# Computing the x projection of the SSD branch directly in column layout, with a broadcast row of the token norms in place of row scaling and PE transposes

A Trainium2 kernel in raw Bass, reviewed for correctness before it was run.

## The reference

~~~python
import math
import jax, jax.numpy as jnp
from jax import lax
import numpy as np
D_MODEL = 2048
BATCH = 1
SEQ = 256
DEPTH = 1
SSM_EXPAND = 2
SSM_D_INNER = SSM_EXPAND * D_MODEL
SSM_HEAD_DIM = 64
SSM_HEADS = SSM_D_INNER // SSM_HEAD_DIM
SSM_GROUPS = 8
SSM_HEADS_PER_GROUP = SSM_HEADS // SSM_GROUPS
SSM_STATE = 128
SSM_CONV = 4
SSM_CHUNK = 256
SSM_CONV_CH = SSM_D_INNER + 2 * SSM_GROUPS * SSM_STATE
ATT_HEAD_DIM = 64
ATT_HEADS = D_MODEL // (2 * ATT_HEAD_DIM)
ATT_QK = 2 * ATT_HEADS * ATT_HEAD_DIM
ATT_V = ATT_HEADS * 2 * ATT_HEAD_DIM
Q_BLOCK = 128
ROPE_THETA = 10000.0
FFN_HIDDEN = (((8 * D_MODEL + 2) // 3 + 255) // 256) * 256
IN_SIZES = (SSM_D_INNER, SSM_CONV_CH, SSM_HEADS, ATT_QK, ATT_QK, ATT_V, D_MODEL, D_MODEL)
IN_TOTAL = sum(IN_SIZES)
NORM_EPS = 1e-6
SUBLN_EPS = 1e-5
kernel_name = "hybrid_gated_ssd_diffattn_swiglu"
def _in_splits():
    out, acc = [], 0
    for n in IN_SIZES[:-1]:
        acc += n
        out.append(acc)
    return out
def rms_norm(x, w, eps):
    xf = x.astype(jnp.float32)
    y = xf * lax.rsqrt(jnp.mean(xf * xf, axis=-1, keepdims=True) + eps)
    return (y * w.astype(jnp.float32)).astype(x.dtype)
def rotary(x, positions):
    half = x.shape[-1] // 2
    inv_freq = ROPE_THETA ** (-jnp.arange(half, dtype=jnp.float32) / half)
    ang = positions.astype(jnp.float32)[:, None] * inv_freq[None, :]
    cos = jnp.cos(ang)[None, :, None, :]
    sin = jnp.sin(ang)[None, :, None, :]
    xf = x.astype(jnp.float32)
    x1, x2 = xf[..., :half], xf[..., half:]
    return jnp.concatenate([x1 * cos - x2 * sin, x2 * cos + x1 * sin], axis=-1).astype(x.dtype)
def causal_depthwise_conv(u, w, b):
    k = w.shape[0]
    out = lax.conv_general_dilated(
        u, w[:, None, :].astype(u.dtype), window_strides=(1,), padding=[(k - 1, 0)],
        dimension_numbers=('NWC', 'WIO', 'NWC'), feature_group_count=u.shape[-1])
    return out + b.astype(u.dtype)
def ssd_chunked(xs, dt, A, Bm, Cm):
    b, s, g, r, p = xs.shape
    n = Bm.shape[-1]
    l = SSM_CHUNK
    pad = (-s) % l
    xdt = xs.astype(jnp.float32) * dt[..., None]
    dA = dt * A
    Bf = Bm.astype(jnp.float32)
    Cf = Cm.astype(jnp.float32)
    if pad:
        xdt = jnp.pad(xdt, ((0, 0), (0, pad), (0, 0), (0, 0), (0, 0)))
        dA = jnp.pad(dA, ((0, 0), (0, pad), (0, 0), (0, 0)))
        Bf = jnp.pad(Bf, ((0, 0), (0, pad), (0, 0), (0, 0)))
        Cf = jnp.pad(Cf, ((0, 0), (0, pad), (0, 0), (0, 0)))
    c = (s + pad) // l
    xdt = xdt.reshape(b, c, l, g, r, p)
    Bc = Bf.reshape(b, c, l, g, n)
    Cc = Cf.reshape(b, c, l, g, n)
    a_cs = jnp.cumsum(jnp.transpose(dA.reshape(b, c, l, g, r), (0, 3, 4, 1, 2)), axis=-1)
    causal = jnp.tril(jnp.ones((l, l), dtype=bool))
    decay_in = jnp.exp(jnp.where(causal, a_cs[..., :, None] - a_cs[..., None, :], -jnp.inf))
    cb = jnp.einsum('bclgn,bcsgn->bgcls', Cc, Bc)
    y_diag = jnp.einsum('bgrcls,bcsgrp->bclgrp', cb[:, :, None] * decay_in, xdt)
    decay_to_end = jnp.transpose(jnp.exp(a_cs[..., -1:] - a_cs), (0, 3, 4, 1, 2))
    states = jnp.einsum('bclgn,bclgrp->bcgrpn', Bc, xdt * decay_to_end[..., None])
    a_tot = jnp.pad(a_cs[..., -1], ((0, 0), (0, 0), (0, 0), (1, 0)))
    t_cs = jnp.cumsum(a_tot, axis=-1)
    chunk_causal = jnp.tril(jnp.ones((c + 1, c + 1), dtype=bool))
    decay_chunk = jnp.exp(jnp.where(chunk_causal, t_cs[..., :, None] - t_cs[..., None, :], -jnp.inf))
    states = jnp.concatenate([jnp.zeros_like(states[:, :1]), states], axis=1)
    states_in = jnp.einsum('bgrzc,bcgrpn->bzgrpn', decay_chunk, states)[:, :-1]
    decay_from_start = jnp.transpose(jnp.exp(a_cs), (0, 3, 4, 1, 2))
    y_off = jnp.einsum('bclgn,bcgrpn->bclgrp', Cc, states_in) * decay_from_start[..., None]
    y = (y_diag + y_off).reshape(b, c * l, g, r, p)
    return y[:, :s]
def mamba2_branch(z, xbc, dt_raw, conv_w, conv_b, dt_bias, a_log, d_skip, norm_w):
    b, s, _ = z.shape
    G, R, P, N = SSM_GROUPS, SSM_HEADS_PER_GROUP, SSM_HEAD_DIM, SSM_STATE
    xbc = jax.nn.silu(causal_depthwise_conv(xbc, conv_w, conv_b))
    xs, Bm, Cm = jnp.split(xbc, [SSM_D_INNER, SSM_D_INNER + G * N], axis=-1)
    xs = xs.reshape(b, s, G, R, P)
    Bm = Bm.reshape(b, s, G, N)
    Cm = Cm.reshape(b, s, G, N)
    dt = jax.nn.softplus(dt_raw.astype(jnp.float32) + dt_bias.astype(jnp.float32)).reshape(b, s, G, R)
    A = -jnp.exp(a_log.astype(jnp.float32)).reshape(G, R)
    y = ssd_chunked(xs, dt, A, Bm, Cm)
    y = y + d_skip.astype(jnp.float32).reshape(G, R)[..., None] * xs.astype(jnp.float32)
    y = y.reshape(b, s, SSM_D_INNER) * jax.nn.silu(z.astype(jnp.float32))
    y = y.reshape(b, s, G, SSM_D_INNER // G)
    y = y * lax.rsqrt(jnp.mean(y * y, axis=-1, keepdims=True) + SUBLN_EPS)
    y = y.reshape(b, s, SSM_D_INNER) * norm_w.astype(jnp.float32)
    return y.astype(z.dtype)
def diff_attention(q, k, v, q_norm_w, k_norm_w, lq1, lk1, lq2, lk2, subln_w, lam_init):
    b, s, _ = q.shape
    H, Dh = ATT_HEADS, ATT_HEAD_DIM
    q = q.reshape(b, s, 2 * H, Dh)
    k = k.reshape(b, s, 2 * H, Dh)
    v = v.reshape(b, s, H, 2 * Dh).astype(jnp.float32)
    pos = jnp.arange(s, dtype=jnp.int32)
    q = rotary(rms_norm(q, q_norm_w, NORM_EPS), pos).astype(jnp.float32)
    k = rotary(rms_norm(k, k_norm_w, NORM_EPS), pos).astype(jnp.float32)
    f = lambda t: t.astype(jnp.float32)
    lam = jnp.exp(jnp.sum(f(lq1) * f(lk1))) - jnp.exp(jnp.sum(f(lq2) * f(lk2))) + lam_init
    scale = Dh ** -0.5
    outs = []
    for i in range(s // Q_BLOCK):
        q0 = i * Q_BLOCK
        kv = q0 + Q_BLOCK
        sc = jnp.einsum('bqhd,bkhd->bhqk', q[:, q0:kv], k[:, :kv]) * scale
        mask = jnp.arange(kv)[None, :] <= (q0 + jnp.arange(Q_BLOCK))[:, None]
        sc = jnp.where(mask, sc, -jnp.inf)
        pr = jax.nn.softmax(sc, axis=-1).reshape(b, H, 2, Q_BLOCK, kv)
        wts = pr[:, :, 0] - lam * pr[:, :, 1]
        outs.append(jnp.einsum('bhqk,bkhe->bqhe', wts, v[:, :kv]))
    o = jnp.concatenate(outs, axis=1)
    o = rms_norm(o, subln_w, SUBLN_EPS) * (1.0 - lam_init)
    return o.reshape(b, s, ATT_V).astype(q.dtype)
def setup_inputs(seed: int = 0) -> dict:
    key = jax.random.key(seed)
    ks = jax.random.split(key, 24)
    f32 = jnp.float32
    L = DEPTH
    def normal(k, shape, scale):
        return jax.random.normal(k, shape, f32) * scale
    dt0 = jnp.exp(jax.random.uniform(ks[5], (L, SSM_HEADS), f32, math.log(1e-3), math.log(1e-1)))
    return {
        'x': normal(ks[0], (BATCH, SEQ, D_MODEL), 1.0),
        'mix_norm_w': 1.0 + normal(ks[1], (L, D_MODEL), 0.02),
        'w_in': normal(ks[2], (L, D_MODEL, IN_TOTAL), D_MODEL ** -0.5),
        'conv_w': normal(ks[3], (L, SSM_CONV, SSM_CONV_CH), SSM_CONV ** -0.5),
        'conv_b': normal(ks[4], (L, SSM_CONV_CH), 0.02),
        'dt_bias': dt0 + jnp.log(-jnp.expm1(-dt0)),
        'a_log': jnp.log(jax.random.uniform(ks[6], (L, SSM_HEADS), f32, 1.0, 16.0)),
        'd_skip': 1.0 + normal(ks[7], (L, SSM_HEADS), 0.02),
        'ssm_norm_w': 1.0 + normal(ks[8], (L, SSM_D_INNER), 0.02),
        'w_ssm_proj': normal(ks[9], (L, SSM_D_INNER, D_MODEL), SSM_D_INNER ** -0.5),
        'q_norm_w': 1.0 + normal(ks[10], (L, ATT_HEAD_DIM), 0.02),
        'k_norm_w': 1.0 + normal(ks[11], (L, ATT_HEAD_DIM), 0.02),
        'lambda_q1': normal(ks[12], (L, ATT_HEAD_DIM), 0.1),
        'lambda_k1': normal(ks[13], (L, ATT_HEAD_DIM), 0.1),
        'lambda_q2': normal(ks[14], (L, ATT_HEAD_DIM), 0.1),
        'lambda_k2': normal(ks[15], (L, ATT_HEAD_DIM), 0.1),
        'subln_w': 1.0 + normal(ks[16], (L, 2 * ATT_HEAD_DIM), 0.02),
        'w_attn_proj': normal(ks[17], (L, ATT_V, D_MODEL), ATT_V ** -0.5),
        'w_out': normal(ks[18], (L, D_MODEL, D_MODEL), D_MODEL ** -0.5),
        'ffn_norm_w': 1.0 + normal(ks[19], (L, D_MODEL), 0.02),
        'w_ffn_gate': normal(ks[20], (L, D_MODEL, FFN_HIDDEN), D_MODEL ** -0.5),
        'w_ffn_up': normal(ks[21], (L, D_MODEL, FFN_HIDDEN), D_MODEL ** -0.5),
        'w_ffn_down': normal(ks[22], (L, FFN_HIDDEN, D_MODEL), FFN_HIDDEN ** -0.5),
    }
def reference(x, mix_norm_w, w_in, conv_w, conv_b, dt_bias, a_log, d_skip, ssm_norm_w, w_ssm_proj,
              q_norm_w, k_norm_w, lambda_q1, lambda_k1, lambda_q2, lambda_k2, subln_w, w_attn_proj,
              w_out, ffn_norm_w, w_ffn_gate, w_ffn_up, w_ffn_down):
    splits = _in_splits()
    for layer in range(DEPTH):
        lam_init = 0.8 - 0.6 * math.exp(-0.3 * layer)
        h = rms_norm(x, mix_norm_w[layer], NORM_EPS)
        proj = jnp.einsum('bsd,dn->bsn', h, w_in[layer])
        z, xbc, dt_raw, q, k, v, g_ssm, g_att = jnp.split(proj, splits, axis=-1)
        y_ssm = mamba2_branch(z, xbc, dt_raw, conv_w[layer], conv_b[layer], dt_bias[layer],
                              a_log[layer], d_skip[layer], ssm_norm_w[layer])
        y_att = diff_attention(q, k, v, q_norm_w[layer], k_norm_w[layer], lambda_q1[layer],
                               lambda_k1[layer], lambda_q2[layer], lambda_k2[layer],
                               subln_w[layer], lam_init)
        b_ssm = jnp.einsum('bse,ed->bsd', y_ssm, w_ssm_proj[layer])
        b_att = jnp.einsum('bse,ed->bsd', y_att, w_attn_proj[layer])
        merged = jax.nn.sigmoid(g_ssm) * b_ssm + jax.nn.sigmoid(g_att) * b_att
        x = x + jnp.einsum('bsd,de->bse', merged, w_out[layer]).astype(x.dtype)
        h = rms_norm(x, ffn_norm_w[layer], NORM_EPS)
        a = jax.nn.silu(jnp.einsum('bsd,df->bsf', h, w_ffn_gate[layer])) * jnp.einsum('bsd,df->bsf', h, w_ffn_up[layer])
        x = x + jnp.einsum('bsf,fd->bsd', a, w_ffn_down[layer]).astype(x.dtype)
    return x
_drawn_inputs = setup_inputs
def setup_inputs(seed=0):
    import zlib
    import numpy as np
    out = dict(_drawn_inputs(seed))
    spreads = {}
    factors = {'conv_b': 4.219,
     'd_skip': 8.0,
     'ssm_norm_w': 5.824,
     'q_norm_w': 6.723,
     'k_norm_w': 7.165,
     'lambda_q2': 8.0,
     'subln_w': 7.018,
     'ffn_norm_w': 4.587}
    for name, (base, spread) in spreads.items():
        noise = np.random.default_rng([zlib.crc32(name.encode()), seed]).standard_normal(out[name].shape)
        drawn = base * np.exp(spread * noise) if base else spread * noise
        out[name] = __import__('jax').numpy.asarray(drawn.astype(out[name].dtype))
    for name, factor in factors.items():
        out[name] = (out[name] * factor).astype(out[name].dtype)
    return out
~~~

## The kernel before

This version passed the check below.

Parts that the change does not touch are left out, as marked.

~~~python
from contextlib import ExitStack, contextmanager
import concourse.bass as bass
import numpy as np
from concourse import mybir
F32 = mybir.dt.float32
F32R = mybir.dt.float32r
BF16 = mybir.dt.bfloat16
ALU = mybir.AluOpType
ACT = mybir.ActivationFunctionType
AX = mybir.AxisListType.X
P = 128
T = 256
TT = T // P
D = 2048
KD = D // P
DI = 2 * D
KI = DI // P
HS = 64
HP = 64
G = 8
HG = HS // G
NS = 128
TAPS = 4
XBC = DI + 2 * G * NS
NA = 16
DH = 64
STARTED = 2
FF = 5632
KF = FF // P
CW = 512
CT = CW // P
UK = 2
RING = 4
LEAD = 4
UPC = KD // UK
WARM_START, WARM_TILE, WARM_UNIT = 8, 12, 0
H_STEPS = ((4, 5), (6,), (7,), (), (), (), (), ())
H_UNITS = ((2, 3), (4, 5), (6,), (7,), (), (), (), ())
X_PIECES = ((0, 1), (1, 2), (2, 4), (4, 6), (6, 8))
FFN_SEVENS = (0, 1)
FFN_PLAIN = 2
FFN_HEAD = ("G0", "G1", "U0", "U1", "G2", "G3", "U2", "U3",
            "g0", "P1A", "g1", "P5A", "g2", "P6A", "g3", "P1B", "P7A", "u0", "P6B", "u1", "P7B", "u2", "P5B", "u3")
FFN_PAIR = ("P2A", "P2B", "g0", "P4A", "g1", "P1A", "P4B", "g2", "P5A", "P1B", "P6A", "g3", "P7A",
            "P3A", "u0", "P6B", "P3B", "u1", "P7B", "u2", "P5B", "u3")
FFN_TAIL = tuple(name for name in FFN_PAIR if name[:2] not in ("P1", "P5", "P6", "P7"))
FFN_DOWN = ("D0", "D1", "D2", "D3")
PRODUCTS = ("P1", "P2", "P3", "P5", "P7", "P6", "P4")
# ... lines 49 to 51 left out
PROJ_SETS = KI // (2 * UK)
PROJ_SEVENS = (2, 5)
OUT_SETS = KD // (2 * UK)
OUT_ORDER = (0, 2, 1, 3)
OUT_SEVEN = 1
OUT_FIRST = 2 * PROJ_SETS
SEVEN_AT = [g * PROJ_SETS + s for g in range(2) for s in PROJ_SEVENS] + [OUT_FIRST + q * OUT_SETS + OUT_ORDER.index(OUT_SEVEN) for q in range(2)]
MIXED = [(s, n) for s in range(OUT_FIRST + 2 * OUT_SETS) for n in range(len(PRODUCTS) if s in SEVEN_AT else 4)]
PROJ_GROUP = MIXED.index((PROJ_SETS, 0))
OUT_AT = 2 * PROJ_GROUP
MORE = len(SEVEN_AT) * (len(PRODUCTS) - 4)
V_SETS = KD // (2 * UK)
V_SEVEN = 1
V_ORDER = ((0, 2, 1, 3), (0, 1, 2, 3))
VALUES = [(q, at, n) for q in range(2) for at in range(V_SETS) for n in range(len(PRODUCTS) if V_ORDER[q][at] == V_SEVEN else 4)]
V_MORE = 2 * (len(PRODUCTS) - 4)
DOWN_SETS = KF // (2 * UK)
DOWN_ORDER = ((0, 1, 2, 3, 5, 4, 7, 8, 6, 9, 10), (0, 2, 1, 3, 4, 5, 7, 6, 8, 9, 10))
DOWN_SEVENS = ((2, 4, 6), (2, 4, 6))
DOWN_PRODUCTS = ("P1", "P3", "P5", "P2", "P7", "P6", "P4")
DOWN_SLOT = (0, 2, 0, 3, 1, 2, 3)
DOWN = [(g, s, n) for g in range(2) for s in DOWN_ORDER[g] for n in range(len(PRODUCTS) if s in DOWN_SEVENS[g] else 4)]
SUM_OF = {"P5": 1, "P7": 2, "P6": 3, "P4": 4}
FIRST_DOWN = 4 * DOWN_SETS + 3 * len(DOWN_SEVENS[0])
SEVENTH = [(g, s) for g in range(2) for s in DOWN_ORDER[g] if s in DOWN_SEVENS[g]]
COL_Z = 0
COL_X = DI
COL_BC = COL_X + DI
COL_DT = COL_X + XBC
COL_Q = COL_DT + HS
COL_K = COL_Q + D
COL_V = COL_K + D
COL_GS = COL_V + D
COL_GA = COL_GS + D
NORM_EPS = 1e-6
SUBLN_EPS = 1e-5
LAM_INIT = 0.8 - 0.6 * float(np.exp(-0.3 * 0))
MASKED = -1e30
MAX, SUM, INVERSE, RATIO, SQUARES, SCRATCH, RSTD, ATT_COLUMNS = 0, 4, 8, 12, 14, 16, 18, 32
C_ID, C_TRI, C_MASK_SL, C_MASK_QK, C_ROPE = 0, P, 2 * P, 3 * P, 4 * P
C_ALL = C_ROPE + TT * 2 * DH
R_CONV = 2 * (XBC // P)
R_MIX, R_BIAS = 0, KD
R_FFN, R_SSM = R_BIAS + XBC // P, R_BIAS + XBC // P + KD
R_SUB = R_SSM + KI
R_ALL = R_SUB + 1
# ... lines 98 to 133 left out
def layer(nc, x, mix_norm_w, w_in, conv_w, conv_b, dt_bias, a_log, d_skip, ssm_norm_w, w_ssm_proj,
# ... lines 135 to 137 left out
    with ctx:
# ... lines 139 to 141 left out
        def sem(name):
            return ctx.enter_context(nc.semaphore(name))
# ... lines 144 to 189 left out
        bcast = at("bcast", 202, [P, 9, HS])
        v_s_hi = at("v_s_hi", 151, [P, 4, UK, P], F32R)
        v_s_lo = at("v_s_lo", 159, [P, 4, UK, P], F32R)
        v_h_sum = at("v_h_sum", 185, [P, 2 * UK, T])
        v_s_sum = at("v_s_sum", 189, [P, 4, UK, P])
        v_row = at("v_row", 185, [P, 2, TT, CW])
        x_row = at("x_row", 119, [P, TT, D])
        rope_in = at("rope_in", 205, [P, TT, 2, DH])
        mask_in = at("mask_in", 206, [P, P])
        yT = at("yT", 87, [P, KI, T])
        y_lo = at("y_lo", 87, [P, KI, T], F32R)
        y_hi = at("y_hi", 119, [P, KI, T], F32R)
        wdt = at("wdt", 167, [P, KD, HS])
        wdt_hi = at("wdt_hi", 171, [P, KD, HS], F32R)
        wdt_lo = at("wdt_lo", 175, [P, KD, HS], F32R)
        decay = at("decay", 167, [P, HG, TT, P])
        edge = at("edge", 135, [P, TT, HS])
        xdt_end = at("xdt_end", 136, [P, CW])
        after = at("after", 201, [P, P])
        acs_b = at("acs_b", 179, [P, 2, HG // 2, T])
        x_proj = at("x_proj", 187, [P, TT, CW])
        conv_x = at("conv_x", 191, [P, CT, T])
        y_row = at("y_row", 195, [P, TT, CW])
        xdt = at("xdt", 199, [P, TT, CW])
        z_row = at("z_row", 203, [P, TT, CW])
        bT = at("bT", 147, [P, T])
        cb = at("cb", 148, [P, 3 * P])
        acsT = at("acsT", 185, [HS, T])
        dtT = at("dtT", 200, [HS, T])
        soft = at("soft", 167, [P, 6, TT * HS])
# ... lines 220 to 252 left out
        x2_dram = nc.dram_tensor("x2_scratch", (T, D), F32, kind="Internal").ap()
        acs_dram = nc.dram_tensor("acs_scratch", (HS, T), F32, kind="Internal").ap()
        acc = [ctx.enter_context(nc.psum_tensor(f"acc{p}", [P, 2, CW], F32)) for p in range(2)]
        side = ctx.enter_context(nc.psum_tensor("side", [P, 4, CW], F32))
# ... lines 257 to 264 left out
        mix_in, mix_T, mix_ready = sem("mix_in"), sem("mix_T"), sem("mix_ready")
        dve_step, pool_step = sem("dve_step"), sem("pool_step")
        ss_ready, rstd_ready = sem("ss_ready"), sem("rstd_ready")
        side_T, side_hi, side_lo = sem("side_T"), sem("side_hi"), sem("side_lo")
        ones_ready, gate_ready = sem("ones_ready"), sem("gate_ready")
        rows_T, cols_ready = sem("rows_T"), sem("cols_ready")
        lam_sums, lam_exps = sem("lam_sums"), sem("lam_exps")
        conv_first, conv_done = sem("conv_first"), sem("conv_done")
        sq_read = sem("sq_read")
        bc_rows_ready, bc_T, x_rows_ready, x_T = sem("bc_rows_ready"), sem("bc_T"), sem("x_rows_ready"), sem("x_T")
        bc_first, bc_conv, bc_ready = sem("bc_first"), sem("bc_conv"), sem("bc_ready")
        row_in = [sem(f"row_in{a}") for a in range(2)]
        qk_T, qkT_ready, scores, max_ready = sem("qk_T"), sem("qkT_ready"), sem("scores"), sem("max_ready")
        prob_ready, wts_ready, wts_T, wtsT_ready = sem("prob_ready"), sem("wts_ready"), sem("wts_T"), sem("wtsT_ready")
        pv, o_sums, o_rstd, o_ready, o_T = sem("pv"), sem("o_sums"), sem("o_rstd"), sem("o_ready"), sem("o_T")
        ya_hi_ready, ya_lo_ready, qk_ready = sem("ya_hi_ready"), sem("ya_lo_ready"), sem("qk_ready")
        wdt_in, wdt_hi_ready, wdt_ready, dt_sum, dt_u, dt_exp = (sem(n) for n in (
            "wdt_in", "wdt_hi_ready", "wdt_ready", "dt_sum", "dt_u", "dt_exp"))
        dtT_sum, dtT_ready = sem("dtT_sum"), sem("dtT_ready")
# ... lines 284 to 583 left out
        def _(act):
# ... lines 585 to 593 left out
            def split_hi():
# ... lines 595 to 598 left out
                if in_loop or n >= RING:
                    act.wait_ge(mm_done, unit.now(1 - RING))
                nc.scalar.activation(w_hi[:, r], w_raw[:, n % RING], ACT.Copy).then_inc(hi_ready, 1)
                unit.step()
            def chunk_done():
                act.wait_ge(mm_done, unit.now(-LEAD))
            def sums(p):
                return acc[p][:].rearrange("p b (n t) -> p (b n) t", t=T)
            act.wait_ge(mix_T, 1)
# ... lines 608 to 618 left out
            def chunk_squares(c, first=False, second=False, table=False):
                for u in range(UPC):
# ... lines 621 to 633 left out
                    if second and u == 5:
                        act.wait_ge(bcast_in, 7 * 16)
                        nc.scalar.activation(decay_rate[:], bcast[:, 1], ACT.Exp).then_inc(lam_exps, 1)
                        act.wait_ge(lam_sums, 2)
                        nc.scalar.activation(lam_parts, lam_dots, ACT.Exp).then_inc(lam_exps, 1)
                    if second and u == 6:
                        act.wait_ge(rows_T, 1)
                        nc.scalar.activation(taps[:].rearrange("p j m -> p (j m)"), side[:, 0, 0:2 * R_CONV], ACT.Copy).then_inc(cols_ready, 1)
                        nc.scalar.activation(cols[:, R_BIAS:R_ALL], side[:, 0, 2 * R_CONV + R_BIAS:2 * R_CONV + R_ALL],
                                             ACT.Copy).then_inc(cols_ready, 1)
                chunk_done()
                if first:
                    act.wait_ge(rstd_ready, TT)
                for t in range(TT):
                    last = nc.scalar.activation(sq[:, t], acc[c][:, t], ACT.Square, scale=x_rstd[:, t:t + 1])
                last.then_inc(sq_read, 1)
            chunk_squares(0, first=True)
            chunk_squares(1, second=True)
            for c in range(2):
                chunk_squares(c, table=c == 0)
# ... lines 654 to 657 left out
            def value_hi(n):
# ... lines 659 to 664 left out
                act.wait_ge(raw_in[source], (v_raws + 4 * (q * V_SETS + s)) * (16 // RING) + 16)
                act.wait_ge(mm_done, unit.now(1 - RING))
                nc.scalar.activation(w_hi[:, unit.slot % RING], w_raw[:, source], ACT.Copy).then_inc(hi_ready, 1)
                unit.step()
            def values_scaled(c):
# ... lines 670 to 673 left out
            for n in range(LEAD, len(VALUES) + LEAD):
# ... lines 675 to 680 left out
                if n in (14, 29):
                    act.wait_ge(mm_done, unit.now(-LEAD))
                    act.wait_ge(v_s_lo_ready, 1)
                    if n == 29:
# ... lines 685 to 688 left out
            values_scaled(3)
            act.wait_ge(cols_ready, 2)
            def side_columns():
                return side[:, 2:4].rearrange("p b (n t) -> p (b n) t", t=T)
            def conv_first_taps(source, tile, buf, n):
                return nc.scalar.activation(buf, source, ACT.Identity, bias=cols[:, bass.ds(tile + (R_BIAS + n), 1)],
                                            scale=taps[:, TAPS - 1, bass.ds(tile + n, 1)])
# ... lines 696 to 712 left out
            def output_hi(h):
                act.wait_ge(o_T, h + 1 + STARTED)
                nc.scalar.activation(ya_hi[:, bass.ds(h, 1)].rearrange("p o t -> p (o t)"), side[:, 0, 0:T], ACT.Copy,
                                     scale=subln_scale).then_inc(ya_hi_ready, 1)
            def chunk_with_heads(a):
                for u in range(UPC):
# ... lines 719 to 731 left out
            with repeat(act, 2, [(unit, 2 * UPC)]) as i:
                for c in range(2):
                    chunk_with_heads(i * 4 + 2 * c)
                    for t in range(TT):
                        last = nc.scalar.activation(bc_row[:, t, bass.ds(i * (2 * CW) + c * CW, CW)], acc[c][:, t], ACT.Copy,
                                                    scale=x_rstd[:, t:t + 1])
                    last.then_inc(acc_free[c], 1)
            act.wait_ge(wdt_in, 16)
            nc.scalar.activation(wdt_hi[:], wdt[:], ACT.Copy).then_inc(wdt_hi_ready, 1)
            for n in range(4):
                chunk_with_heads(8 + 2 * n)
                nc.scalar.activation(merge_a[:, n], acc[n % 2][:], ACT.Copy).then_inc(acc_free[n % 2], 1)
            act.wait_ge(dtT_sum, 1)
            nc.scalar.activation(dtT[:], side[0:HS, 1, 0:T], ACT.Copy).then_inc(dtT_ready, 1)
            act.wait_ge(pv, NA + STARTED)
            for c in range(4):
                for u in range(UPC):
                    split_hi()
                    if u == 2:
                        act.wait_ge(bc_T, c + 1)
                        for n in range(CT):
                            last = conv_first_taps(side_columns()[:, n:n + 1], c * CT + DI // P, bc[:, c * CT + n:c * CT + n + 1], n)
                        last.then_inc(bc_first, 1)
                    if u == 5:
                        for t in range(TT):
                            last = nc.scalar.activation(merge_a[:, c, t], merge_a[:, c, t], ACT.Sigmoid, scale=x_rstd[:, t:t + 1])
                        last.then_inc(gate_ready, 1)
                    if c == 0 and u == 3:
                        act.wait_ge(dt_u, 1)
                        nc.scalar.activation(soft[:, 2], soft[:, 1], ACT.Exp).then_inc(dt_exp, 1)
            act.wait_ge(acs_sum, 1)
            nc.scalar.activation(neg_acs[:].rearrange("p t h -> p (t h)"), side[:, 1, 0:TT * HS], ACT.Copy, scale=-1.0).then_inc(acs_ready, 1)
            nc.scalar.activation(acsT[:], side[0:HS, 2, 0:T], ACT.Copy).then_inc(acs_ready, 1)
            act.wait_ge(acs_ready, 2)
            def tail_squares(g):
                act.wait_ge(y_gated, g + 1)
                for t in range(TT):
                    last = nc.scalar.activation(z_row[:, t], y_row[:, t], ACT.Square, accum_out=y_ss[:, t:t + 1])
                last.then_inc(y_squared, 1)
            def x_chunk(g, head):
                for u in range(UPC):
                    split_hi()
                    if head and u < 2 * G // CT:
# ... lines 775 to 778 left out
                        nc.scalar.activation(edge[:].rearrange("p t h -> p (t h)"), side[:, 3, 0:TT * HS], ACT.Exp).then_inc(edge_ready, 1)
                    if u == 4 and not head:
                        tail_squares(g - 1)
                    if u == 6:
                        if head:
                            act.wait_ge(bc_ready, 2 * G // CT)
                        else:
                            act.wait_ge(cb_sum, g)
                        nc.scalar.activation(bT[:], bc[:, bass.ds(g, 1)].rearrange("p o t -> p (o t)"), ACT.Copy).then_inc(bT_ready, 1)
                chunk_done()
                for t in range(TT):
                    last = nc.scalar.activation(x_proj[:, t], acc[0][:, t], ACT.Copy, scale=x_rstd[:, t:t + 1])
                last.then_inc(x_rows_ready, 1)
            def exps(g, hf, head):
                act.wait_ge(acs_masked, g * 2 + (hf + 1))
                if hf == 0 and not head:
                    act.wait_ge(y_sum, g)
                for h4 in range(HG // 2):
                    h = hf * (HG // 2) + h4
                    for t in range(TT):
                        last = nc.scalar.activation(decay[:, h, t], acs_b[:, hf, h4, t * P:(t + 1) * P], ACT.Exp,
                                                    bias=neg_acs[:, t, bass.ds(g * HG + h, 1)])
                last.then_inc(decay_exp, 1)
            def z_chunk(g, head):
                for u in range(UPC):
                    split_hi()
                    if u == 0:
                        act.wait_ge(x_T, g + 1)
                        for n in range(CT):
                            last = conv_first_taps(sums(0)[:, n], g * CT, conv_x[:, n], n)
                        last.then_inc(conv_first, 1)
                    if u == 1:
                        act.wait_ge(cb_sum, g + 1)
                        nc.scalar.activation(cb[:], side[:, 0, 0:3 * P], ACT.Copy).then_inc(cb_ready, 1)
                    if u == 2:
                        act.wait_ge(conv_done, g + 1)
                        nc.scalar.activation(conv_x[:], conv_x[:], ACT.Silu).then_inc(xs_ready, 1)
                        exps(g, 0, head)
                    if u == 3:
# ... lines 818 to 832 left out
            for c in range(4):
# ... lines 834 to 843 left out
                for t in range(TT):
                    last = nc.scalar.activation(gate_s[:, c, t], acc[c % 2][:, t], ACT.Sigmoid, scale=x_rstd[:, t:t + 1])
                last.then_inc(acc_free[c % 2], 1)
            def merged_hi(c):
                act.wait_ge(m_T, c + 1)
# ... lines 849 to 1020 left out
        def _(dve):
# ... lines 1022 to 1061 left out
            def mask_and_vectors():
                dve.wait_ge(bcast_in, 7 * 16)
                dve.wait_ge(tables_in, 16)
                for n in range(2):
                    nc.vector.tensor_tensor_reduce(out=o_sq[:, n, 0:DH], in0=bcast[:, 5 + 2 * n], in1=bcast[:, 6 + 2 * n], scale=1.0,
                                                   scalar=0.0, op0=ALU.mult, op1=ALU.add,
                                                   accum_out=lam_dots[:, n:n + 1]).then_inc(lam_sums, 1)
                nc.vector.memset(mask_late[:, 0], 0.0)
                nc.vector.tensor_copy(mask_late[:, 1], mask_in[:])
                nc.vector.tensor_copy(dt_bias_b[:], bcast[:, 0])
                nc.vector.tensor_copy(d_skip_b[:], bcast[:, 2])
            def lambdas():
                dve.wait_ge(lam_exps, 2)
                link(nc.vector.tensor_tensor(minus_lam, lam_parts[:, 1:2], lam_parts[:, 0:1], ALU.subtract))
                link(nc.vector.tensor_scalar(minus_lam, minus_lam, -LAM_INIT, None, ALU.add))
                dve.wait_ge(cols_ready, 2)
                link(nc.vector.tensor_scalar(subln_scale, cols[:, R_SUB:R_SUB + 1], 1.0 - LAM_INIT, None, ALU.mult))
            half = DH // 2
# ... lines 1080 to 1089 left out
            def qk_chunk(which, i, c, head=False, second=False):
                for u in range(UPC):
# ... lines 1092 to 1096 left out
                        rope_tables()
                    if which == 0 and isinstance(i, int) and (i, c, u) == (1, 0, 2):
                        dve.wait_ge(side_lo, KD // 2)
                        value_sums()
                    if which == 0 and isinstance(i, int) and (i, c, u) == (1, 1, 2):
                        dve.wait_ge(v_s_hi_ready, 1)
                        nc.vector.tensor_tensor(v_s_lo[:], v_s_sum[:], v_s_hi[:].bitcast(F32), ALU.subtract).then_inc(v_s_lo_ready, 1)
                    if second and u == LEAD:
                        mask_and_vectors()
                    if second and u == UPC - 1:
                        lambdas()
                dve.wait_ge(sq_read, i * 2 + (4 * which + c + 1))
                nc.vector.tensor_reduce(out=qk_ss, in_=sq[:].rearrange("p t (h d) -> p (t h) d", d=DH),
                                        op=ALU.add, axis=AX).then_inc(ss_ready, 1)
                heads, main, swapped = per_head(acc[c][:]), per_head(rot_a[:]), per_head(rot_b[:])
                shape = [P, TT, CW // DH, DH]
                nc.vector.tensor_tensor(main, heads, rope[:, which, :, 0:1].broadcast_to(shape), ALU.mult)
                shape = [P, TT, CW // DH, half]
                nc.vector.tensor_tensor(swapped[..., 0:half], heads[..., half:DH],
                                        rope[:, which, :, 1:2, 0:half].broadcast_to(shape), ALU.mult)
                nc.vector.tensor_tensor(swapped[..., half:DH], heads[..., 0:half],
                                        rope[:, which, :, 1:2, half:DH].broadcast_to(shape), ALU.mult).then_inc(acc_free[c], 1)
                dve.wait_ge(acc_free[c], i + (2 + 2 * which))
                link(nc.vector.tensor_tensor(rot_a[:], rot_a[:], rot_b[:], ALU.add))
                dve.wait_ge(rstd_ready, i * 2 + (2 + 4 * which + c + 1))
                for t in range(TT):
                    src = rot_a[:, t].rearrange("p (n s d) -> p n s d", s=2, d=DH)
# ... lines 1124 to 1134 left out
            def value_lo(n):
# ... lines 1136 to 1138 left out
                dve.wait_ge(hi_ready, unit.now(1))
                nc.vector.tensor_tensor(w_lo[:, r], w_raw[:, source], w_hi[:, r].bitcast(F32), ALU.subtract).then_inc(lo_ready, 1)
                unit.step()
            def value_weights(at, one, other):
                return nc.vector.tensor_tensor(w_raw[:, at], w_raw[:, one], w_raw[:, other], ALU.add).then_inc(v_weights, 1)
            def values_combined(q, part):
                if part == 0:
                    dve.wait_ge(mm_done, unit.now(-LEAD))
                    dve.wait_ge(v_p1_ready, q + 1)
                    link(nc.vector.tensor_tensor(v_row[:, 1, 0], side[:, 1], v_row[:, 0, 0], ALU.subtract))
# ... lines 1149 to 1153 left out
            def values_added(c):
                dve.wait_ge(mm_done, unit.now(-LEAD if c == 2 else 1 - LEAD))
                nc.vector.tensor_tensor(v_all[:, :, c * CW:(c + 1) * CW], acc[c % 2][:], v_row[:, c % 2], ALU.add).then_inc(v_added, 1)
                dve.wait_ge(v_added, c + 1)
# ... lines 1158 to 1298 left out
            for c in range(4):
# ... lines 1300 to 1317 left out
                gated = merge_a[:, c]
                nc.vector.tensor_tensor(gated, acc[c % 2][:], gated, ALU.mult).then_inc(acc_free[c % 2], 1)
            def tail_gated(g):
                dve.wait_ge(y_sum, g + 1)
# ... lines 1322 to 1341 left out
                                        ALU.mult).then_inc(yT_ready, 1)
            def x_chunk(g, head):
                for u in range(UPC):
                    split_lo()
                    if not head:
                        if u == 3:
                            tail_gated(g - 1)
                        if u == 6:
                            tail_normed(g - 1)
            def conv_taps(g, back):
                for n in range(CT):
                    last = conv_other_taps(sums(0)[:, n], g * CT, conv_x[:, n], n, back)
                if back < TAPS - 1:
                    link(last)
                else:
                    last.then_inc(conv_done, 1)
            def decays(g, hf):
                dve.wait_ge(decay_exp, g * 2 + (hf + 1))
                if hf == 0:
                    dve.wait_ge(cb_ready, g + 1)
                heads = decay[:, hf * 4:hf * 4 + 4]
                blocks = cb[:].rearrange("p (n l) -> p n l", l=P)[:, 0:3:2].unsqueeze(1).broadcast_to([P, HG // 2, TT, P])
                nc.vector.tensor_tensor(heads, heads, blocks, ALU.mult).then_inc(decay_ready, 1)
            def z_chunk(g, head):
                by_head = "p (h d) -> p h d"
                for u in range(UPC):
                    split_lo()
                    if u == 0:
                        dve.wait_ge(conv_first, g + 1)
                        for back in range(1, TAPS):
                            conv_taps(g, back)
                    if u == 1 and not head:
                        tail_transposed(g - 1)
                    if u == 2:
                        dve.wait_ge(conv_done, g + 1)
                        nc.vector.sem_inc(acc_free[0], 1)
                    if u == 3:
                        decays(g, 0)
                    if u == 4:
                        decays(g, 1)
                    if u == 5:
                        dve.wait_ge(xs_T, g + 1)
                        for t in range(TT):
                            last = nc.vector.tensor_tensor(
                                xdt[:, t].rearrange(by_head, d=HP), side[:, 2 + t].rearrange(by_head, d=HP),
# ... lines 1387 to 1391 left out
                        nc.vector.tensor_tensor(
                            xdt_end[:].rearrange(by_head, d=HP), xdt[:, 0].rearrange(by_head, d=HP),
                            edge[:, 0, bass.ds(g * HG, HG)].unsqueeze(2).broadcast_to([P, HG, HP]), ALU.mult).then_inc(xdt_end_ready, 1)
            x_chunk(0, True)
            z_chunk(0, True)
# ... lines 1397 to 1419 left out
            def mixed_lo(n):
# ... lines 1421 to 1423 left out
                dve.wait_ge(hi_ready, unit.now(1))
                nc.vector.tensor_tensor(w_lo[:, r], w_raw[:, source], w_hi[:, r].bitcast(F32), ALU.subtract).then_inc(lo_ready, 1)
                unit.step()
            def proj_weights(at, one, other):
# ... lines 1428 to 1770 left out
        def _(pool):
# ... lines 1772 to 1824 left out
            pool.wait_ge(const_in, 16)
            pool.wait_ge(acs_ready, 2)
            pool.dma_start(acs_dram[:], acsT[:]).then_inc(acs_out, 16)
            pool.wait_ge(acs_out, 16)
# ... lines 1829 to 1849 left out
        def _(pe):
            unit, pair = Tally(), Tally()
            def rows_unit(p, k0, stat_hi, stat_lo, first, last, seeded=False):
                r = unit.slot % RING
                pe.wait_ge(lo_ready, unit.step())
                for kk in range(UK):
                    for t in range(TT):
                        cut = slice(t * P, (t + 1) * P)
                        for n, (a, w) in enumerate(((stat_hi, w_hi), (stat_hi, w_lo), (stat_lo, w_hi))):
                            done = nc.tensor.matmul(acc[p][:, t], a[:, k0 + kk, cut], w[:, r, kk], start=first and kk == n == 0,
                                                    stop=last and kk == UK - 1 and n == 2, skip_group_check=seeded)
                done.then_inc(mm_done, 1)
            def chunk(p, hi, lo, units=UPC, between=None):
                pe.wait_ge(acc_free[p], pair.now(1))
                for u in range(units):
                    rows_unit(p, u * UK, hi, lo, u == 0, u == units - 1)
                    if between is not None:
                        between(u)
                if p:
                    pair.step()
            def transpose(out_at, in_):
                return nc.tensor.transpose(out_at, in_, ident)
            def keep_warm(times):
                for _ in range(times):
                    nc.tensor.matmul(acc[1][:, 0, 0:P], ones[:], ones[:], start=True, stop=True)
            pe.wait_ge(ones_ready, 1)
            keep_warm(WARM_START)
            pe.wait_ge(ident_ready, 1)
            pe.wait_ge(mix_in, 16)
            nc.tensor.transpose(acc[1][:, 1, 0:KD], rows[R_MIX:R_BIAS, 2], ident[0:KD, 0:KD]).then_inc(mix_T, 1)
            def vector_columns():
                pe.wait_ge(rows_in, 6 * 16)
                nc.tensor.transpose(side[:, 0, 0:R_CONV], rows[0:R_CONV, 0], ident[0:R_CONV, 0:R_CONV])
                nc.tensor.transpose(side[:, 0, R_CONV:2 * R_CONV], rows[0:R_CONV, 1], ident[0:R_CONV, 0:R_CONV])
                nc.tensor.transpose(side[:, 0, 2 * R_CONV:2 * R_CONV + R_ALL], rows[0:R_ALL, 2],
                                    ident[0:R_ALL, 0:R_ALL]).then_inc(rows_T, 1)
            def h_columns(b, t):
                for k in (2 * b, 2 * b + 1):
# ... lines 1888 to 1899 left out
                for b in H_UNITS[u]:
                    if b >= 4:
                        pe.wait_ge(side_lo, b - 3)
                    h_transposed(b)
                if u + 1 < UPC:
                    pe.wait_ge(side_lo, u + 2)
            keep_warm(WARM_UNIT)
            pe.wait_ge(side_lo, 1)
            chunk(0, h_hi, h_lo, between=h_between)
            def vectors_between(u):
                if u == 4:
                    vector_columns()
            pe.wait_ge(mix_ready, 1)
            chunk(1, h_hi, h_lo, between=vectors_between)
            with repeat(pe, 3, [(unit, 2 * UPC), (pair, 1)]) as i:
                for c in range(2):
                    chunk(c, h_hi, h_lo)
            def one_product(out_at, hi_of, lo_of, first, last, seeded=False):
                r = unit.slot % RING
                pe.wait_ge(lo_ready, unit.step())
                for kk in range(UK):
                    for n, (a, w) in enumerate(((hi_of(kk), w_hi), (hi_of(kk), w_lo), (lo_of(kk), w_hi))):
                        done = nc.tensor.matmul(out_at, a, w[:, r, kk], start=first and kk == n == 0, stop=last and kk == UK - 1 and n == 2,
                                                skip_group_check=seeded)
                done.then_inc(mm_done, 1)
            def seven_products(order, k, stationary, tables, first=True, last=True):
                def block(n, t):
                    cut = slice(t * P, (t + 1) * P)
                    return [lambda kk, x=x: x[:, k + n * UK + kk, cut] for x in stationary]
                def sums(n):
                    return [lambda kk, s=s: s[:, n, kk] for s in tables]
                for name in order:
# ... lines 1932 to 1943 left out
                    if name == "P4":
                        one_product(acc[0][:, 1], *block(1, 1), False, False)
            pe.wait_ge(cols_ready, 2)
            pe.wait_ge(v_s_lo_ready, 1)
            for q in range(2):
                if q == 0:
                    for p in range(2):
                        pe.wait_ge(acc_free[p], pair.now(1))
                        for s in V_ORDER[0][:2]:
                            for n in range(2):
                                rows_unit(p, 2 * UK * s + UK * n, h_hi, h_lo, s == n == 0, False)
                for s in V_ORDER[q][2 - 2 * q:]:
# ... lines 1956 to 1960 left out
                    for p in range(2):
                        if s == 0:
                            pe.wait_ge(acc_free[p], pair.now(1))
                        for n in range(2):
                            rows_unit(p, 2 * UK * s + UK * n, h_hi, h_lo, s == n == 0, s == V_SETS - 1 and n == 1)
# ... lines 1966 to 2061 left out
            def bc_columns(c):
# ... lines 2063 to 2065 left out
                else:
                    pe.wait_ge(bc_conv, c)
                to_columns(bc_row, c * CW).then_inc(bc_T, 1)
            def branch_between(c):
                def between(u):
                    if c == 0 and u == 0:
                        dt_rows()
# ... lines 2073 to 2083 left out
            def y_products(g, hf):
# ... lines 2085 to 2092 left out
                if hf:
                    pe.wait_ge(xdt_end_ready, g + 1)
                    pe.wait_ge(xrow_ready, g + 1)
                    nc.tensor.matmul(side[:, 2], cb[:, P:2 * P], xdt_end[:], start=True, stop=True).then_inc(y_sum, 1)
            def tail_between(g):
                def between(u):
                    if u in (2, 3):
                        y_products(g, u - 2)
                return between
            def y_columns(g):
                pe.wait_ge(y_ready, g + 1)
                pe.wait_ge(xrow_ready, g + 1)
                to_columns(y_row, 0).then_inc(y_T, 1)
            def z_between(g, first=False):
                def between(u):
                    if u == 0:
                        pe.wait_ge(x_rows_ready, g + 1)
                        for n in range(CT):
                            for t in range(TT):
                                at_col = (n % 2) * T + t * P
                                last = transpose(acc[0][:, n // 2, at_col:at_col + P], x_proj[:, t, n * P:(n + 1) * P])
                        last.then_inc(x_T, 1)
                        pe.wait_ge(bT_ready, g + 1)
                        if first:
                            pe.wait_ge(acs_ready, 2)
                        else:
                            pe.wait_ge(y_added, g)
                        c_rows = bc[:, bass.ds(g + G, 1)].rearrange("p o t -> p (o t)")
                        c_late = bc[:, bass.ds(g + G, 1), P:T].rearrange("p o t -> p (o t)")
                        nc.tensor.matmul(side[:, 0, 0:T], bT[:, 0:P], c_rows, start=True, stop=True)
                        nc.tensor.matmul(side[:, 0, T:T + P], bT[:, P:T], c_late, start=True, stop=True).then_inc(cb_sum, 1)
                        if not first:
                            y_columns(g - 1)
                    if u == 4:
                        pe.wait_ge(xs_ready, g + 1)
                        if not first:
                            pe.wait_ge(yT_ready, g)
                        for n in range(CT):
                            for t in range(TT):
                                last = transpose(side[:, 2 + t, n * P:(n + 1) * P], conv_x[:, n, t * P:(t + 1) * P])
                        last.then_inc(xs_T, 1)
                return between
            chunk(0, h_hi, h_lo)
            chunk(1, h_hi, h_lo, between=z_between(0, True))
            with repeat(pe, G - 1, [(unit, 2 * UPC), (pair, 1)]) as i:
                chunk(0, h_hi, h_lo, between=tail_between(i))
                chunk(1, h_hi, h_lo, between=z_between(i + 1))
            def last_columns(u):
                if u == 0:
                    y_columns(G - 1)
            for c, between in enumerate((tail_between(G - 1), last_columns, None, None)):
                chunk(c % 2, h_hi, h_lo, between=between)
            def merged_columns(c):
                pe.wait_ge(m_ready, c + 1)
                if c % 2:
# ... lines 2148 to 2152 left out
            for g in range(2):
                for s in range(PROJ_SETS):
# ... lines 2155 to 2163 left out
                    for p in range(2):
                        if s == 0:
                            pe.wait_ge(acc_free[p], pair.now(1))
                        for n in range(2):
                            rows_unit(p, k + UK * n, y_hi, y_lo, s == n == 0, s == PROJ_SETS - 1 and n == 1)
# ... lines 2169 to 2301 left out
def kernel(**inputs):
# ... lines 2303 to 2310 left out
    aps = [nc.dram_tensor(n, a.shape, F32, kind="ExternalInput").ap() for n, a in arrays.items()]
    out = nc.dram_tensor("out", (1, T, D), F32, kind="ExternalOutput").ap()
# ... lines 2313 to 2316 left out
~~~

## The change

The x chunks used to be computed as token rows, scaled by `x_rstd` on ScalarE, transposed back into `acc[0]` by TensorE and then convolved. The change makes the weights the stationary operand and `h` the moving one, so that each chunk lands in PSUM as channels by tokens and the transposes disappear. The token scale now lies along the free axis. It is therefore built once as a row on every partition (`ones` times `diag(x_rstd)`), parked in `rstd_row`, copied to `x_rstd_row` before the x phase, and applied by VectorE during evacuation into `x_cols`, which also frees `acc[0]` earlier.

~~~diff
--- before.py
+++ after.py
@@ -195,8 +195,10 @@
         v_row = at("v_row", 185, [P, 2, TT, CW])
         x_row = at("x_row", 119, [P, TT, D])
         rope_in = at("rope_in", 205, [P, TT, 2, DH])
         mask_in = at("mask_in", 206, [P, P])
+        rstd_diag = at("rstd_diag", 203, [P, TT, P])
+        rstd_row = at("rstd_row", 205, [P, T])
         yT = at("yT", 87, [P, KI, T])
         y_lo = at("y_lo", 87, [P, KI, T], F32R)
         y_hi = at("y_hi", 119, [P, KI, T], F32R)
         wdt = at("wdt", 167, [P, KD, HS])
@@ -206,9 +208,10 @@
         edge = at("edge", 135, [P, TT, HS])
         xdt_end = at("xdt_end", 136, [P, CW])
         after = at("after", 201, [P, P])
         acs_b = at("acs_b", 179, [P, 2, HG // 2, T])
-        x_proj = at("x_proj", 187, [P, TT, CW])
+        x_cols = at("x_cols", 187, [P, CT, T])
+        x_rstd_row = at("x_rstd_row", 175, [P, T])
         conv_x = at("conv_x", 191, [P, CT, T])
         y_row = at("y_row", 195, [P, TT, CW])
         xdt = at("xdt", 199, [P, TT, CW])
         z_row = at("z_row", 203, [P, TT, CW])
@@ -270,9 +273,9 @@
         rows_T, cols_ready = sem("rows_T"), sem("cols_ready")
         lam_sums, lam_exps = sem("lam_sums"), sem("lam_exps")
         conv_first, conv_done = sem("conv_first"), sem("conv_done")
         sq_read = sem("sq_read")
-        bc_rows_ready, bc_T, x_rows_ready, x_T = sem("bc_rows_ready"), sem("bc_T"), sem("x_rows_ready"), sem("x_T")
+        bc_T, x_cols_ready = sem("bc_T"), sem("x_cols_ready")
         bc_first, bc_conv, bc_ready = sem("bc_first"), sem("bc_conv"), sem("bc_ready")
         row_in = [sem(f"row_in{a}") for a in range(2)]
         qk_T, qkT_ready, scores, max_ready = sem("qk_T"), sem("qkT_ready"), sem("scores"), sem("max_ready")
         prob_ready, wts_ready, wts_T, wtsT_ready = sem("prob_ready"), sem("wts_ready"), sem("wts_T"), sem("wtsT_ready")
@@ -640,8 +643,12 @@
                         act.wait_ge(rows_T, 1)
                         nc.scalar.activation(taps[:].rearrange("p j m -> p (j m)"), side[:, 0, 0:2 * R_CONV], ACT.Copy).then_inc(cols_ready, 1)
                         nc.scalar.activation(cols[:, R_BIAS:R_ALL], side[:, 0, 2 * R_CONV + R_BIAS:2 * R_CONV + R_ALL],
                                              ACT.Copy).then_inc(cols_ready, 1)
+                    if second and u == UPC - 1:
+                        act.wait_ge(rows_T, 2)
+                        act.wait_ge(norms_in, 3 * 16)
+                        nc.scalar.activation(rstd_row[:], side[:, 1, 0:T], ACT.Copy).then_inc(cols_ready, 1)
                 chunk_done()
                 if first:
                     act.wait_ge(rstd_ready, TT)
                 for t in range(TT):
@@ -761,8 +768,9 @@
                         nc.scalar.activation(soft[:, 2], soft[:, 1], ACT.Exp).then_inc(dt_exp, 1)
             act.wait_ge(acs_sum, 1)
             nc.scalar.activation(neg_acs[:].rearrange("p t h -> p (t h)"), side[:, 1, 0:TT * HS], ACT.Copy, scale=-1.0).then_inc(acs_ready, 1)
             nc.scalar.activation(acsT[:], side[0:HS, 2, 0:T], ACT.Copy).then_inc(acs_ready, 1)
+            nc.scalar.activation(x_rstd_row[:], rstd_row[:], ACT.Copy).then_inc(acs_ready, 1)
             act.wait_ge(acs_ready, 2)
             def tail_squares(g):
                 act.wait_ge(y_gated, g + 1)
                 for t in range(TT):
@@ -784,12 +792,8 @@
                             act.wait_ge(bc_ready, 2 * G // CT)
                         else:
                             act.wait_ge(cb_sum, g)
                         nc.scalar.activation(bT[:], bc[:, bass.ds(g, 1)].rearrange("p o t -> p (o t)"), ACT.Copy).then_inc(bT_ready, 1)
-                chunk_done()
-                for t in range(TT):
-                    last = nc.scalar.activation(x_proj[:, t], acc[0][:, t], ACT.Copy, scale=x_rstd[:, t:t + 1])
-                last.then_inc(x_rows_ready, 1)
             def exps(g, hf, head):
                 act.wait_ge(acs_masked, g * 2 + (hf + 1))
                 if hf == 0 and not head:
                     act.wait_ge(y_sum, g)
@@ -802,11 +806,11 @@
             def z_chunk(g, head):
                 for u in range(UPC):
                     split_hi()
                     if u == 0:
-                        act.wait_ge(x_T, g + 1)
+                        act.wait_ge(x_cols_ready, g + 1)
                         for n in range(CT):
-                            last = conv_first_taps(sums(0)[:, n], g * CT, conv_x[:, n], n)
+                            last = conv_first_taps(x_cols[:, n], g * CT, conv_x[:, n], n)
                         last.then_inc(conv_first, 1)
                     if u == 1:
                         act.wait_ge(cb_sum, g + 1)
                         nc.scalar.activation(cb[:], side[:, 0, 0:3 * P], ACT.Copy).then_inc(cb_ready, 1)
@@ -1102,8 +1106,13 @@
                         dve.wait_ge(v_s_hi_ready, 1)
                         nc.vector.tensor_tensor(v_s_lo[:], v_s_sum[:], v_s_hi[:].bitcast(F32), ALU.subtract).then_inc(v_s_lo_ready, 1)
                     if second and u == LEAD:
                         mask_and_vectors()
+                    if second and u == LEAD + 1:
+                        dve.wait_ge(rstd_ready, TT)
+                        for t in range(TT):
+                            last = nc.vector.tensor_scalar(rstd_diag[:, t], ident, x_rstd[:, t:t + 1], None, ALU.mult)
+                        last.then_inc(lam_sums, 1)
                     if second and u == UPC - 1:
                         lambdas()
                 dve.wait_ge(sq_read, i * 2 + (4 * which + c + 1))
                 nc.vector.tensor_reduce(out=qk_ss, in_=sq[:].rearrange("p t (h d) -> p (t h) d", d=DH),
@@ -1347,11 +1356,17 @@
                         if u == 3:
                             tail_gated(g - 1)
                         if u == 6:
                             tail_normed(g - 1)
+                if head:
+                    dve.wait_ge(acs_ready, 3)
+                dve.wait_ge(mm_done, unit.now(-LEAD))
+                nc.vector.tensor_tensor(x_cols[:], sums(0), x_rstd_row[:].unsqueeze(1).broadcast_to([P, CT, T]), ALU.mult).then_inc(x_cols_ready, 1)
+                dve.wait_ge(x_cols_ready, g + 1)
+                nc.vector.sem_inc(acc_free[0], 1)
             def conv_taps(g, back):
                 for n in range(CT):
-                    last = conv_other_taps(sums(0)[:, n], g * CT, conv_x[:, n], n, back)
+                    last = conv_other_taps(x_cols[:, n], g * CT, conv_x[:, n], n, back)
                 if back < TAPS - 1:
                     link(last)
                 else:
                     last.then_inc(conv_done, 1)
@@ -1371,11 +1386,8 @@
                         for back in range(1, TAPS):
                             conv_taps(g, back)
                     if u == 1 and not head:
                         tail_transposed(g - 1)
-                    if u == 2:
-                        dve.wait_ge(conv_done, g + 1)
-                        nc.vector.sem_inc(acc_free[0], 1)
                     if u == 3:
                         decays(g, 0)
                     if u == 4:
                         decays(g, 1)
@@ -1866,8 +1878,27 @@
                     if between is not None:
                         between(u)
                 if p:
                     pair.step()
+            def columns_unit(p, k0, first, last):
+                r = unit.slot % RING
+                pe.wait_ge(lo_ready, unit.step())
+                for kk in range(UK):
+                    for n in range(CT):
+                        cut = slice(n * P, (n + 1) * P)
+                        for m, (w, a) in enumerate(((w_hi, h_hi), (w_hi, h_lo), (w_lo, h_hi))):
+                            done = nc.tensor.matmul(acc[p][:, n // 2, n % 2 * T:(n % 2 + 1) * T], w[:, r, kk, cut], a[:, k0 + kk],
+                                                    start=first and kk == m == n % 2 == 0, stop=last and kk == UK - 1 and m == 2,
+                                                    skip_group_check=True)
+                done.then_inc(mm_done, 1)
+            def chunk_of_columns(p, between=None):
+                pe.wait_ge(acc_free[p], pair.now(1))
+                for u in range(UPC):
+                    columns_unit(p, u * UK, u == 0, u == UPC - 1)
+                    if between is not None:
+                        between(u)
+                if p:
+                    pair.step()
             def transpose(out_at, in_):
                 return nc.tensor.transpose(out_at, in_, ident)
             def keep_warm(times):
                 for _ in range(times):
@@ -1905,11 +1936,18 @@
                     pe.wait_ge(side_lo, u + 2)
             keep_warm(WARM_UNIT)
             pe.wait_ge(side_lo, 1)
             chunk(0, h_hi, h_lo, between=h_between)
+            def rstd_rows():
+                pe.wait_ge(lam_sums, 3)
+                for t in range(TT):
+                    last = nc.tensor.matmul(side[:, 1, t * P:(t + 1) * P], ones[:], rstd_diag[:, t], start=True, stop=True)
+                last.then_inc(rows_T, 1)
             def vectors_between(u):
                 if u == 4:
                     vector_columns()
+                if u == 6:
+                    rstd_rows()
             pe.wait_ge(mix_ready, 1)
             chunk(1, h_hi, h_lo, between=vectors_between)
             with repeat(pe, 3, [(unit, 2 * UPC), (pair, 1)]) as i:
                 for c in range(2):
@@ -2105,14 +2143,8 @@
                 to_columns(y_row, 0).then_inc(y_T, 1)
             def z_between(g, first=False):
                 def between(u):
                     if u == 0:
-                        pe.wait_ge(x_rows_ready, g + 1)
-                        for n in range(CT):
-                            for t in range(TT):
-                                at_col = (n % 2) * T + t * P
-                                last = transpose(acc[0][:, n // 2, at_col:at_col + P], x_proj[:, t, n * P:(n + 1) * P])
-                        last.then_inc(x_T, 1)
                         pe.wait_ge(bT_ready, g + 1)
                         if first:
                             pe.wait_ge(acs_ready, 2)
                         else:
@@ -2131,12 +2163,12 @@
                             for t in range(TT):
                                 last = transpose(side[:, 2 + t, n * P:(n + 1) * P], conv_x[:, n, t * P:(t + 1) * P])
                         last.then_inc(xs_T, 1)
                 return between
-            chunk(0, h_hi, h_lo)
+            chunk_of_columns(0)
             chunk(1, h_hi, h_lo, between=z_between(0, True))
             with repeat(pe, G - 1, [(unit, 2 * UPC), (pair, 1)]) as i:
-                chunk(0, h_hi, h_lo, between=tail_between(i))
+                chunk_of_columns(0, between=tail_between(i))
                 chunk(1, h_hi, h_lo, between=z_between(i + 1))
             def last_columns(u):
                 if u == 0:
                     y_columns(G - 1)
~~~

## The check

The check is the build for the chip, then a run in the instruction-level simulator with its race detector on. The run must end, and the outputs must be finite and agree with the reference within bounds. The ways it can end:

A. it passes
B. a data race: two accesses to the same memory (SBUF, PSUM or DRAM) that nothing orders, a PSUM bank conflict among them
C. a semaphore race: a wait that different increments can meet, or an increment or clear that is not ordered with a wait and can change what the wait sees
D. deadlock or hang: instructions wait on each other for ever, whether the build finds the cycle, the simulator stops, or the run times out
E. NaN or inf turns up in an output or on the way
F. wrong values: finite, but they differ from the reference by more than the check allows
G. a read of memory that was never written or still holds another tile's data, or an access out of bounds
H. the build refuses the kernel: no space, an operand or instruction that the hardware rules do not allow, or a check of the builder such as low-precision accumulation
I. the chip stops the program with an error

## The review, before the run

**PSUM accumulation in `columns_unit`.** Each bank holds two 256-column groups. `start=first and kk == m == n % 2 == 0` fires only for n=0 and n=2, the first matmul issued in each bank. The PSUM page of the Trainium skill says that such a start clears the written-bits of the whole 2 KiB bank. The first write of n=1 or n=3 therefore finds clear bits and overwrites, and later k steps add. `skip_group_check=True` covers the odd halves, which have no start. Safe.

**Layout.** Block n goes to `acc[p][:, n // 2, n % 2 * T:...]`. `sums(0)` flattens this to index n, the place the old transposes filled. Weight columns `cut` give channels, and `h` gives tokens t*128+p. `rstd_row` uses the same token order. ones^T @ diag(rstd) yields rstd[n] on every partition.

**Unit counts.** `columns_unit` takes one `lo_ready` step and gives one `mm_done`, like `rows_unit`. After eight `split_lo` calls, VectorE stands LEAD=4 units ahead, so `unit.now(-LEAD)` is the end of this chunk. ScalarE's `chunk_done` used the same expression. The last x units were split earlier, so this wait closes no cycle.

**`acc_free[0]`.** There is still one increment per g, moved from z `u == 2` to the end of `x_chunk`, behind `dve.wait_ge(x_cols_ready, g + 1)`. Neither ScalarE nor PE transposes touch `acc[0]` in this phase any more.

**`x_cols` reuse.** ScalarE reads it before `conv_first`, which VectorE waits on before the next write. VectorE's own reads precede `conv_done`. ScalarE waits for that before `exps`, and `decays` waits for `decay_exp`, so dropping the explicit `conv_done` wait loses nothing.

**`conv_x` reuse.** ScalarE no longer waits `x_T`. VectorE waited `xs_T` for g-1 before raising `x_cols_ready` for g, so PE's reads stay ordered before the overwrite.

**Setup semaphores.** `lam_sums` goes 1, 2, 3, all from VectorE. ScalarE still needs 2, PE needs 3.
- VectorE reaches second-chunk u=5 with unit 17. That split needs `mm_done` 14, and PE at `between(6)` has issued 15, so PE's wait is met.
- ScalarE at u=7 splits unit 19 and needs `mm_done` 16. PE passes `rstd_rows`, then runs unit 15, whose lo split is ready. `rows_T` reaches 2.

`cols_ready` and `acs_ready` gain a third ordered ScalarE increment, and existing waits for 2 keep their meaning.

**`side[:, 1]`.** The h transposes ended with `side_lo` 8 in chunk 0. The vector columns use bank 0. PE's later writes to bank 1 wait for `cols_ready` only up to 2, but they follow many `hi_ready` → `lo_ready` steps issued after the third copy.

**SBUF overlays.**
- `rstd_diag` covers 203–204, which is `bcast` rows 4–7. VectorE has already read rows 5–8 at u=LEAD. Row 4 and `rope_in` appear to belong to `norms_in`, used by the rope tables before the first chunk's rotation.
- `rstd_row` covers 205–206, on `rope_in`. ScalarE waits `norms_in` 48, and VectorE's reads reach it through `lam_sums` 3 and `rows_T` 2. `mask_in` starts at 206.
- `x_rstd_row` covers 175–176, on `wdt_lo`. `acs_sum` comes after PE's dt products. `decay` ends at 175 and `acs_b` starts at 179.
- `z_row` (203–207) is written only after the copy.

**dtypes.** `ones` must be plain fp32 to pair with `rstd_diag`. Its declaration is not shown, and neither is its lifetime beyond warm-up.

**Least trust.** `rstd_row` must survive the whole attention phase at 205–206, and the attention buffers are among the omitted lines. An overlap there would overwrite the scales, or give a race. The late copy to 175 suggests that the lifetimes were mapped.

Chances: A 69%, B 7%, C 2%, D 3%, E 2%, F 9%, G 2%, H 6%, I 0%.

Forecast: A.

## The result

The version failed with a data race.

~~~text
RaceCondition: Single-core race (core 0)
WRITE(rstd_diag_99) without proper synchronization with prior op READ(bcast_90) which is DVE instruction #54, but this WRITE is only synchronized with DVE instructions through #50.
Prior Instruction I-4903 : DVE TENSOR_TENSOR_REDUCE wait:S[tables_in]>=16 out=[dt.float32@o_sq_87_set:[[256, 128], [1, 64]], dt.float32@small_68_set+18:[[128, 128], [1, 1]]] in=[dt.float32@bcast_90_set+320:[[576, 128], [1, 64]], dt.float32@bcast_90_set+384:[[576, 128], [1, 64]], 0, 1] isa_opcode=174 verify=True op_name=TENSOR_TENSOR_REDUCE rd1_en=True subdim=0 shape=CustomDveShape.TTSS imm2=0.0 row=1 perf_max=0 stateful=False 
Current Instruction I-4912 : DVE TensorScalarPtr wait:S[rstd_ready]>=2 out=[dt.float32@rstd_diag_99_set:[[256, 128], [1, 128]]] in=[dt.float32@ident_56_set:[[128, 128], [1, 128]], dt.float32@small_68_set+4:[[128, 128], [1, 1]]] op0=AluOpType.mult reverse0=False op1=AluOpType.bypass reverse1=False apply_transpose=False is_tensor_scalar_addr=False is_scalar_tensor_tensor=False is_tensor_tensor_scan=False negate_second_output=False 
~~~

## The repair

A later version passed the same check. Against the failing version:

~~~diff
--- before.py
+++ after.py
@@ -190,19 +190,19 @@
         bcast = at("bcast", 202, [P, 9, HS])
         v_s_hi = at("v_s_hi", 151, [P, 4, UK, P], F32R)
         v_s_lo = at("v_s_lo", 159, [P, 4, UK, P], F32R)
         v_h_sum = at("v_h_sum", 185, [P, 2 * UK, T])
         v_s_sum = at("v_s_sum", 189, [P, 4, UK, P])
         v_row = at("v_row", 185, [P, 2, TT, CW])
         x_row = at("x_row", 119, [P, TT, D])
         rope_in = at("rope_in", 205, [P, TT, 2, DH])
         mask_in = at("mask_in", 206, [P, P])
-        rstd_diag = at("rstd_diag", 203, [P, TT, P])
+        rstd_diag = at("rstd_diag", 193, [P, TT, P])
         rstd_row = at("rstd_row", 205, [P, T])
         yT = at("yT", 87, [P, KI, T])
         y_lo = at("y_lo", 87, [P, KI, T], F32R)
         y_hi = at("y_hi", 119, [P, KI, T], F32R)
         wdt = at("wdt", 167, [P, KD, HS])
         wdt_hi = at("wdt_hi", 171, [P, KD, HS], F32R)
         wdt_lo = at("wdt_lo", 175, [P, KD, HS], F32R)
         decay = at("decay", 167, [P, HG, TT, P])
         edge = at("edge", 135, [P, TT, HS])
~~~

## Why

**The overlay.** `bcast = at("bcast", 202, [P, 9, HS])` holds 9 × 64 fp32 values, 2304 bytes per partition, so it runs from 202 to 204.25 KiB. The change adds `rstd_diag = at("rstd_diag", 203, [P, TT, P])`, 2 × 128 fp32 values, 1024 bytes, 203 to 204 KiB. In elements of `bcast` that is 256 to 511, which is rows 4 to 7.

**The reader.** At `u == LEAD` in the second chunk, `mask_and_vectors()` issues two reduces on VectorE. The one with n = 0 reads `bcast[:, 5]` and `bcast[:, 6]`, elements 320 to 447. The message shows exactly these operands, `bcast_90_set+320` and `bcast_90_set+384`, as DVE instruction #54. The one with n = 1 reads rows 7 and 8.

**The writer.** One unit later, at `u == LEAD + 1`, VectorE issues `nc.vector.tensor_scalar(rstd_diag[:, t], ident, x_rstd[:, t:t + 1], None, ALU.mult)`. For t = 0 it writes elements 256 to 383 of the old `bcast`, rows 4 and 5. Row 5 is still an input of #54. The message names this write: offset 0 of `rstd_diag_99_set`, scale at `small_68_set+4`.

**What orders them.** Both run on VectorE, and only program order puts the read first. The check does not count that as completion, so it wants a wait that reaches #54. The write's own wait, `dve.wait_ge(rstd_ready, TT)`, concerns the production of `x_rstd`, not the reads of `bcast`. Everything VectorE had waited on by then reached #50 only.

The reduces do signal, through `.then_inc(lam_sums, 1)`, but the waits on it in the code shown are ScalarE's `act.wait_ge(lam_sums, 2)` at its `u == 5` and PE's `pe.wait_ge(lam_sums, 3)`, which comes after the write. VectorE's first explicit wait on a result of that step is `dve.wait_ge(lam_exps, 2)` in `lambdas()` at `u == UPC - 1`, after the write.

The t = 1 write covers rows 6 and 7. It overlaps both reduces in the same way, though the tool stopped at the first pair.

**The repair.** Its single changed line is `rstd_diag = at("rstd_diag", 193, [P, TT, P])`. The buffer now lies at 193 to 194 KiB, just past `v_row` (185 to 193) and `v_s_sum` (189 to 193). It shares no byte with `bcast`, so there is nothing left to order. This cures the conflict, and the version passed.

`conv_x` (191 to 195) does cover the new place, but it belongs to the x phase. ScalarE, its first writer there, has by then waited for PE's reads of `rstd_diag` through `act.wait_ge(rows_T, 2)`.

The column products, the evacuation into `x_cols`, the moved `acc_free[0]` increment and `rstd_row` at 205 are unchanged in the passing version, so none of them caused this failure.

Keeping address 203 and adding `dve.wait_ge(lam_sums, 2)` before the loop over t should also order the pair, since that value means both reduces are done. Not run.

**Not settled.** The evidence does not say which wait carried the order as far as #50, nor which instruction last reads row 4.

## On a chip

Harm on a chip looks unlikely: this is a write after a read on one engine, with the second reduce, a memset, three copies and the next `split_lo` subtract issued between #54 and the write. The PSUM page of the Trainium skill calls VectorE's queue strict FIFO. The same-engine hazard measured on the skill's VectorE page is a read after a write, which one intervening VectorE op removed; that page measures no write after a read between two instructions, so this is an inference.

## The review in hindsight

The review found the overlap exactly: "`rstd_diag` covers 203–204, which is `bcast` rows 4–7." It then closed the point with "VectorE has already read rows 5–8 at u=LEAD." That sentence takes issue order on one engine for completion. The review named semaphores for `rstd_row` on `rope_in` and for `x_rstd_row` on `wdt_lo`, but named none for these rows.

The code gave the answer. Between the reduces and the write, VectorE's only explicit wait in the added block is `dve.wait_ge(rstd_ready, TT)`, which says nothing about the reduces. Their semaphore, `lam_sums`, is waited on by ScalarE and PE in the code shown, not by VectorE.

The kernel also shows VectorE waiting for its own work. The same diff writes `x_cols` and then issues `dve.wait_ge(x_cols_ready, g + 1)` before its own `sem_inc`, and dependent VectorE steps elsewhere go through `link(...)`. The review quoted that `x_cols_ready` wait without applying its rule to the overlay.

"Least trust" went to `rstd_row` at 205, which the passing version leaves where it was. Data race received 7%.

## What to carry to other kernels

When a new buffer is laid over an old one by address, list the last readers and writers of every overlapped byte and name the wait or explicit drain that separates each from the new writer, also when both run on one engine. Between two VectorE instructions, issue order alone does not satisfy the race detector. A wait placed just before the write may concern another operand, so check which producer it covers. Placing a short-lived scratch on bytes that nothing uses at that time can cost less than a new wait, but the users of those bytes before and after it need the same check.
